# A change to a kernel

A Trainium2 kernel in Tile for eight cores. Each change is traced through the code before it is run; then its result is given, and at the end why.

## The inputs

From the reference program:

~~~python
D_MODEL = 2048
BATCH = 1
SEQ = 256
DEPTH = 2
N_MIXERS = 2
EPS = 1e-6
CONV_WIDTH = 4
SSD_EXPAND = 2
SSD_D_INNER = SSD_EXPAND * D_MODEL
SSD_HEAD_DIM = 64
SSD_HEADS = SSD_D_INNER // SSD_HEAD_DIM
SSD_GROUPS = 8
SSD_HEADS_PER_GROUP = SSD_HEADS // SSD_GROUPS
SSD_D_STATE = 128
SSD_CHUNK = 128
SSD_BC_WIDTH = SSD_GROUPS * SSD_D_STATE
SSD_CONV_DIM = SSD_D_INNER + 2 * SSD_BC_WIDTH
SSD_PROJ = SSD_D_INNER + SSD_CONV_DIM + SSD_HEADS
ML_D_INNER = 2 * D_MODEL
ML_HEADS = 8
ML_V_DIM = ML_D_INNER // ML_HEADS
ML_QK_DIM = ML_V_DIM // 2
ML_QK_WIDTH = 2 * ML_HEADS * ML_QK_DIM
ML_CHUNK = 64
ML_PROJ = ML_QK_WIDTH + 3 * ML_D_INNER + 2 * ML_HEADS
N_SSD = (DEPTH + 1) // 2
N_ML = DEPTH // 2
kernel_name = "hybrid_ssd_mlstm_adaln_trunk"
F32 = jnp.float32
~~~

The reference program's inputs, by name, type and shape, before any split over the cores:

~~~text
x: bfloat16 [1, 256, 2048]
c: bfloat16 [1, 2048]
norm_w: bfloat16 [2, 2048]
ada_w: bfloat16 [2, 2048, 6144]
ada_b: bfloat16 [2, 6144]
ssd_w_in: bfloat16 [1, 2048, 10304]
ssd_conv_w: bfloat16 [1, 4, 6144]
ssd_conv_b: bfloat16 [1, 6144]
ssd_dt_bias: bfloat16 [1, 64]
ssd_a_log: bfloat16 [1, 64]
ssd_d: bfloat16 [1, 64]
ssd_norm_w: bfloat16 [1, 4096]
ssd_w_out: bfloat16 [1, 4096, 2048]
ml_w_in: bfloat16 [1, 2048, 16400]
ml_conv_w: bfloat16 [1, 4, 4096]
ml_conv_b: bfloat16 [1, 4096]
ml_igate_b: bfloat16 [1, 8]
ml_fgate_b: bfloat16 [1, 8]
ml_norm_w: bfloat16 [1, 4096]
ml_w_out: bfloat16 [1, 4096, 2048]
final_norm_w: bfloat16 [2048]
~~~

## The kernel

This version passes the check below. Parts that the changes do not touch are left out, as marked.

~~~python
from concourse import mybir
import concourse.bass as bass
BF = mybir.dt.bfloat16
F32 = mybir.dt.float32
AF = mybir.ActivationFunctionType
ALU = mybir.AluOpType
AX = mybir.AxisListType
ALL = ("core_a", "core_b", "hbm")
GROUPS = [list(range(8))]
EPS = 1e-6
def input_shard_spec():
    return {
        "ssd_w_out": (None, ALL, None),
        "ml_w_out": (None, ALL, None),
        "ssd_norm_w": (None, ALL),
        "ml_norm_w": (None, ALL),
        "ssd_dt_bias": (None, ALL),
        "ssd_a_log": (None, ALL),
        "ssd_d": (None, ALL),
        "ml_igate_b": (None, ALL),
        "ml_fgate_b": (None, ALL),
    }
def kernel(tc, ins, outs):
# ... lines 24 to 32 left out
    with stack:
        cst = stack.enter_context(tc.sbuf_pool(name="cst", bufs=1))
        wp = stack.enter_context(tc.sbuf_pool(name="wp", bufs=12))
        psA = stack.enter_context(tc.psum_pool(name="psA", bufs=3))
        psM = stack.enter_context(tc.psum_pool(name="psM", bufs=2))
        psY = stack.enter_context(tc.psum_pool(name="psY", bufs=1))
        psS = stack.enter_context(tc.psum_pool(name="psS", bufs=2))
        def acc_t():
            return psA.tile([128, 4, 128], F32, name="acc")
        def mm_t():
            return psM.tile([128, 512], F32, name="mm")
        def sm_t():
            return psS.tile([128, 512], F32, name="sm")
        def wchunk():
            return wp.tile([128, 16, 256], BF, name="wch")
        def t_(shape, dt, name, tag=None):
            return cst.tile(shape, dt, name=name, tag=tag or name)
        def tt(out, a, b, op):
            return dve.tensor_tensor(out=out, in0=a, in1=b, op=op)
        def sts(out, a, s, op0, b, op1):
            return dve.scalar_tensor_tensor(out=out, in0=a, scalar=s, in1=b, op0=op0, op1=op1)
        ET = mybir.EngineType
        stack.enter_context(tc.manual_schedule(engines={ET.PE, ET.Activation, ET.DVE, ET.SP}))
        identf = t_([128, 128], F32, "identf")
# ... lines 57 to 59 left out
        onesb = t_([128, 128], BF, "onesb")
        dve.memset(onesb[:], 1.0)
        onesf = t_([128, 128], F32, "onesf")
# ... lines 63 to 65 left out
        tri = t_([128, 256], F32, "tri")
# ... lines 67 to 69 left out
        negm = t_([128, 128], BF, "negm")
# ... lines 71 to 73 left out
        i3 = t_([72, 8], BF, "i3")
# ... lines 75 to 79 left out
        a3 = t_([72, 256], BF, "a3")
# ... lines 81 to 90 left out
        def ada_bias(l):
            act.dma_start(out=rowsE[0:6, :],
                          in_=ab[l, :, ds(apid * 256, 256)].rearrange("s (j f) -> s j f", f=128))
        ada_bias(0)
        act.dma_start(out=rowsE[6:10, :], in_=ins["norm_w"][:, ds(apid * 256, 256)].rearrange("l (j f) -> l j f", f=128))
        brow = t_([1, 536], BF, "brow")
# ... lines 97 to 103 left out
        def load_ada(l, s, parts=4):
            w = wchunk()
            n = 16 // parts
            for h in range(parts):
                last = sp.dma_start(out=w[:, n * h:n * h + n, :],
                                    in_=ada[l][:, n * h:n * h + n, ds(pid * 256 + s * 2048, 256)])
            return w
# ... lines 111 to 117 left out
        pool.dma_start(out=brow[0:1, 24:536], in_=ins["ssd_conv_b"][0:1, ds(gpid * 512, 512)])
        pool.dma_start(out=rows[42:46, :], in_=ins["ssd_norm_w"].rearrange("l (j f) -> (l j) f", f=128))
        xo = t_([32, 2048], BF, "xo", "eBB")
        for h in range(2):
            pool.dma_start(out=xo[16 * h:16 * h + 16, :], in_=ins["x"][0, ds(gpid * 16 + 128 * h, 16), :])
        def dep(inst, on, sync, reason):
            nm = lambda x: getattr(x, "ins", x)
            tc.add_manual_dep(nm(inst), nm(on).name, mybir.DependencyInfo(
                mybir.DependencyClass.Sync if sync else mybir.DependencyClass.NoSync, mybir.DependencyReason.DATA), reason=reason)
        Wi = ins["ssd_w_in"][0].rearrange("(k p) c -> p k c", p=128)
        Wm = ins["ml_w_in"][0].rearrange("(k p) c -> p k c", p=128)
        w_dt = t_([128, 16, 8], BF, "w_dt")
        sp.dma_start(out=w_dt[:], in_=Wi[:, :, ds(pid * 8 + 10240, 8)])
        def load_cols(W, off, stride):
            w = wchunk()
            for h in range(4):
                lds.append(sp.dma_start(out=w[:, 4 * h:4 * h + 4, :], in_=W[:, 4 * h:4 * h + 4, ds(pid * stride + off, 256)]))
            return w
        lds = []
        w_x = [load_cols(Wi, 4096 + 256 * i, 512) for i in range(2)]
        ident = t_([128, 128], BF, "ident")
        dve.tensor_copy(ident[:], identf[:])
        tiny = t_([1, 2], F32, "tiny")
        def preload(f):
            act.activation(tiny[0:1, 0:1], nhalf[0:1, 0:1], f)
        cs = t_([16, 128], F32, "cs")
        act.activation(cs[:], crow[:], AF.Silu)
        ps = sm_t()
        pe.matmul(ps[:, 0:16], cs[:], identf[0:16, 0:16], start=True, stop=True)
        c2 = t_([128, 16, 2], BF, "c2")
        dve.tensor_copy(c2[:, :, 0], ps[:, 0:16])
        tt(c2[:, :, 1], ps[:, 0:16], c2[:, :, 0], ALU.subtract)
        def gemv(ps, off, w):
            for j in range(2):
                for k in range(16):
                    o = 2 * (off + j)
                    pe.matmul(ps[:, o:o + 2], w[:, k, j * 128:(j + 1) * 128], c2[:, k, :], start=(k == 0), stop=(k == 15))
        def exchange(dst, src, stream, **kw):
            with tc.collective(replica_groups=GROUPS, shared_outs=[dst], sems=1, stream=stream) as cc:
                inc = cc.remote_dma_broadcast_einops(dst, src, remote_sem=cc.sems[0], **kw)
                cc.wait_inc(cc.sems[0], inc, acquire=[dst])
                return cc.last_trigger
        def fold2(out, ps, n, bias):
            v = ps[:, 0:2 * n].rearrange("p (c two) -> p c two", two=2)
            tt(out, v[:, :, 0], bias, ALU.add)
            tt(out, out, v[:, :, 1], ALU.add)
        powx = []
        ssx = t_([128, 2], F32, "ssx")
        rx = t_([128, 2], F32, "rx")
        xTr = t_([128, 16, 256], BF, "xTr", "s2")
        xnT = [[t_([128, 8, 128], F32, "xnT%d%d" % (h, i), "n%d%d" % (h, i)) for i in range(2)] for h in range(2)]
        rbs = [t_([128, 128], F32, "rb%d" % h) for h in range(2)]
        def colscale(out, col, n=128):
            dg = t_([128, 128], F32, "dg")
            dve.tensor_scalar(out=dg[0:n, 0:n], in0=identf[0:n, 0:n], scalar1=col, scalar2=None, op0=ALU.mult)
            pe.matmul(out, onesf[0:n, :], dg[0:n, 0:n], start=True, stop=True)
        def x_square(h):
            junk = t_([128, 2048], BF, "junk", ("eAA", "eAB")[h])
            act.activation(junk[:], xt[h][:], AF.Square, accum_out=ssx[:, h:h + 1])
        def x_rstd(h):
            dve.tensor_scalar(out=ssx[:, h:h + 1], in0=ssx[:, h:h + 1], scalar1=1.0 / 2048, scalar2=EPS, op0=ALU.mult, op1=ALU.add)
            powx.append(pool.tensor_tensor(out=rx[:, h:h + 1], in0=ssx[:, h:h + 1], in1=nhalf[:], op=ALU.pow))
        def x_bcast(h):
            ps = sm_t()
            colscale(ps[:, 0:128], rx[:, h:h + 1])
            dve.tensor_copy(rbs[h][:], ps[:, 0:128])
        def x_tr(h, kk, eng):
            ps = mm_t()
            for k2 in range(4):
                k = 4 * kk + k2
                pe.matmul(ps[:, 128 * k2:128 * k2 + 128], xt[h][:, k * 128:k * 128 + 128], ident[:], start=True, stop=True)
            v = ps[:].rearrange("p (a b) -> p a b", a=4)
            o = xTr[:, 4 * kk:4 * kk + 4, 128 * h:128 * h + 128]
            if eng is act:
                act.copy(o, v)
            else:
                dve.tensor_copy(o, v)
        def x_norm(h, kks=range(4)):
            for kk in kks:
                tt(xnT[h][kk // 2][:, 4 * (kk % 2):4 * (kk % 2) + 4, :], xTr[:, 4 * kk:4 * kk + 4, 128 * h:128 * h + 128],
                   rbs[h][:].unsqueeze(1).to_broadcast([128, 4, 128]), ALU.mult)
        x_square(0)
        x_tr(0, 0, dve)
        x_tr(0, 1, dve)
        x_rstd(0)
        x_tr(0, 2, act)
        x_tr(0, 3, act)
        m0 = t_([128, 4], F32, "m0")
        M0 = t_([128, 8, 4], F32, "M0")
        ps = sm_t()
        pe.matmul(ps[:, 0:16], rowsE[:], ident[0:16, 0:16], start=True, stop=True)
        prm = t_([128, 16], F32, "prm")
        dve.tensor_copy(prm[:], ps[:, 0:16])
        psm = sm_t()
        gemv(psm, 2, w_sc0)
        gemv(psm, 0, w_sh0)
        fold2(m0[:], psm, 4, prm[:, 0:4])
        sts(m0[:, 2:4], m0[:, 2:4], 1.0, ALU.add, prm[:, 6:8], ALU.mult)
        trig0 = exchange(M0[:], m0[:], "m0", repeat="R p f -> S p R f")
        for p_ in powx:
            dep(trig0, p_, False, "token norms before the exchange")
        dep(lds[4], trig0, True, "loads behind the modulation exchange")
        x_bcast(0)
        x_square(1)
        x_rstd(1)
        x_norm(0)
        for b in range(3):
            dve.tensor_copy(i3[32 * b:32 * b + 8, :], ident[32 * b:32 * b + 8, 32 * b:32 * b + 8])
        sel8 = t_([8, 8, 16], BF, "sel8")
        dve.tensor_copy(sel8[:], ident[0:8, 0:8].unsqueeze(2).to_broadcast([8, 8, 16]))
        for kk in range(4):
            x_tr(1, kk, act)
        prsT = t_([128, 32], F32, "prs")
        prs = prsT[:]
        hb = t_([128, 24], F32, "hb")
        dgx = t_([128, 4, 4, 128], BF, "dgx", "dg_c")
        def prs_make():
            ps = sm_t()
            pe.matmul(ps[:, 0:32], rows[0:64, :], ident[0:64, 16:48], start=True, stop=True)
            pe.matmul(ps[:, 32:56], onesb[0:1, :], brow[0:1, 0:24], start=True, stop=True)
            dve.tensor_copy(prsT[:], ps[:, 0:32])
            dve.tensor_copy(hb[:], ps[:, 32:56])
        def dg_build(js, eng):
            return [eng.tensor_scalar(out=dgx[:, j, k, :], in0=ident[:], scalar1=prs[:, 4 * k + j:4 * k + j + 1], scalar2=None, op0=ALU.mult)
                    for j in js for k in range(4)]
        prs_make()
        for i_ in dg_build([0, 1, 2, 3], pool):
            dep(i_, powx[1], False, "token norms first")
        warm = psY.tile([128, 4, 128], F32, name="yps")
        def warm_up(n):
            for _ in range(n):
                pe.matmul(warm[:], ident[:], negm[:].unsqueeze(1).to_broadcast([128, 4, 128]), start=True, stop=True)
        warm_up(5)
        w_bc = wchunk()
        Wbc = Wi[:, :, 8192:10240].rearrange("p k (b c) -> p k b c", b=2)
        for hf in range(2):
            for b in range(2):
                sp.dma_start(out=w_bc[:, 8 * hf:8 * hf + 8, 128 * b:128 * b + 128], in_=Wbc[:, 8 * hf:8 * hf + 8, b, ds(pid * 128, 128)])
        w_z = [load_cols(Wi, 256 * i, 512) for i in range(2)]
        def load_wout(name):
            Wo = ins[name][0].rearrange("(k p) d -> p k d", p=128)
            res = []
            for i in range(2):
                w = wp.tile([128, 4, 1024], BF, name="wch")
                for h in range(4):
                    sp.dma_start(out=w[:, h, :], in_=Wo[:, h, 1024 * i:1024 * i + 1024])
                res.append(w)
            return res
        sp.dma_start(out=rows2[0:6, :], in_=ab[1, :, ds(pid * 256, 256)].rearrange("s (j f) -> s j f", f=128))
        for qk in range(2):
            sp.dma_start(out=rows2[6 + 8 * qk:14 + 8 * qk, :],
                           in_=ins["ml_conv_w"][0, :, ds(pid * 256 + 2048 * qk, 256)].rearrange("k (j f) -> k j f", f=128))
        mcb = ins["ml_conv_b"][0].rearrange("(q c) -> q c", q=2)
        sp.dma_start(out=rows2[22:26, :], in_=mcb[:, ds(pid * 256, 256)].rearrange("q (j f) -> q j f", f=128))
        sp.dma_start(out=rows2[26:30, :], in_=ins["ml_norm_w"].rearrange("l (j f) -> (l j) f", f=128))
        gbr = t_([1, 2], BF, "gbr")
        sp.dma_start(out=gbr[0:1, 0:1], in_=ins["ml_igate_b"][0:1, :])
        sp.dma_start(out=gbr[0:1, 1:2], in_=ins["ml_fgate_b"][0:1, :])
        w_o1 = load_wout("ssd_w_out")
        w_a1 = [load_ada(0, 2)] + [load_ada(1, s) for s in range(2)]
        iq = len(lds)
        w_q = load_cols(Wm, 0, 256)
        w_k = load_cols(Wm, 2048, 256)
        wgr = t_([128, 16, 16], BF, "wgr")
        sp.dma_start(out=wgr[:], in_=Wm[:, :, 16384:16400])
        w_v = [load_cols(Wm, 4096 + 256 * i, 512) for i in range(2)]
        w_og = [load_cols(Wm, 8192 + 256 * i, 512) for i in range(2)]
        w_mz = [load_cols(Wm, 12288 + 256 * i, 512) for i in range(2)]
        w_o2 = load_wout("ml_w_out")
        w_g1 = load_ada(1, 2)
        fnr = t_([8, 256], BF, "fnr")
        sp.dma_start(out=fnr[:], in_=ins["final_norm_w"].rearrange("(b f) -> b f", f=256))
        Abc = t_([128, 8], F32, "Abc")
        DI = t_([128, 8, 128], BF, "DI")
        def di_make():
            for h in range(8):
                dve.tensor_scalar(out=DI[:, h, :], in0=ident[:], scalar1=hb[:, 16 + h:17 + h], scalar2=None, op0=ALU.mult)
        xres = t_([128, 16, 32], BF, "xres")
        hT = [t_([128, 16, 128], BF, "hT_%d" % h, "hT%d" % h) for h in range(2)]
        def make_h(h, engs):
            for k in range(16):
                r, j = k // 2, k % 2
                o = hT[h][:, k, :]
                if engs[k % len(engs)] is act:
                    act.activation(o, xnT[h][k // 8][:, k % 8, :], AF.Identity, scale=M0[:, r, 2 + j:3 + j], bias=M0[:, r, j:j + 1])
                else:
                    dve.tensor_scalar(out=o, in0=xnT[h][k // 8][:, k % 8, :], scalar1=M0[:, r, 2 + j:3 + j],
                                      scalar2=M0[:, r, j:j + 1], op0=ALU.mult, op1=ALU.add)
        aW = t_([128, 16, 8], F32, "aW")
        aWb = t_([128, 2, 16, 8], BF, "aWb")
        sh2 = t_([128, 2, 16], BF, "sh2")
        tt(aW[:].rearrange("p (r j) c -> p r j c", j=2), w_dt[:].rearrange("p (r j) c -> p r j c", j=2),
           M0[:, :, 2:4].unsqueeze(3).to_broadcast([128, 8, 2, 8]), ALU.mult)
        dve.tensor_copy(aWb[:, 0], aW[:])
        tt(aWb[:, 1], aW[:], aWb[:, 0], ALU.subtract)
        dve.tensor_copy(sh2[:, 0, :].rearrange("p (r j) -> p r j", j=2), M0[:, :, 0:2])
        tt(sh2[:, 1, :].rearrange("p (r j) -> p r j", j=2), M0[:, :, 0:2], sh2[:, 0, :].rearrange("p (r j) -> p r j", j=2), ALU.subtract)
        make_h(0, [dve, dve, act])
        preload(AF.Softplus)
        def dt_mm():
            psd = sm_t()
            for t in range(2):
                for k in range(16):
                    for i in range(2):
                        pe.matmul(psd[:, 8 + 8 * t:16 + 8 * t], xTr[:, k, 128 * t:128 * t + 128], aWb[:, i, k, :],
                                  start=(k == 0 and i == 0), stop=(k == 15 and i == 1))
            for i in range(2):
                for k in range(16):
                    pe.matmul(psd[:, 0:8], sh2[:, i, k:k + 1].to_broadcast([128, 128]), w_dt[:, k, :],
                              start=(i == 0 and k == 0), stop=(i == 1 and k == 15))
            return psd
        dtb = t_([128, 8], F32, "dtb")
        dts = t_([128, 2, 8], F32, "dts")
        av = t_([128, 2, 8], F32, "av")
        nacs = t_([128, 2, 8], F32, "nacs")
        ares = t_([8, 2, 256], F32, "ares")
        amid = t_([8, 256], BF, "amid")
        def proj(w, h_of):
            ps = acc_t()
            for j in range(2):
                for k in range(16):
                    pe.matmul(ps[:, j, :], w[:, k, 128 * j:128 * j + 128], h_of(k), start=(k == 0), stop=(k == 15))
            return ps[:, 0:2, :]
        def h1(h):
            return lambda k: hT[h][:, k, :]
        bc = t_([128, 2, 256], BF, "bc")
        xs = t_([128, 2, 512], BF, "xs")
        xdt = t_([128, 2, 512], BF, "xdt")
        gTs = [t_([128, 4, 128], BF, "gT%d" % h) for h in range(2)]
        fbs = [t_([128, 128], F32, "fb%d" % h) for h in range(2)]
        Md = {}
        Ed = {}
        BLK = {"AA": (0, 0), "AB": (0, 1), "BB": (1, 1)}
        def dt_rest(psd):
            tt(dtb[:], psd[:, 0:8], hb[:, 0:8], ALU.add)
            for t in range(2):
                sts(dts[:, t, :], psd[:, 8 + 8 * t:16 + 8 * t], rx[:, t:t + 1], ALU.mult, dtb[:], ALU.add)
            act.activation(dts[:], dts[:], AF.Softplus)
            act.activation(Abc[:], hb[:, 8:16], AF.Exp)
        def av_make():
            sts(av[:], dts[:], -1.0, ALU.mult, Abc[:].unsqueeze(1).to_broadcast([128, 2, 8]), ALU.mult)
        def acs_mm():
            ps2 = sm_t()
            pe.matmul(ps2[0:8, 0:256], av[:, 0, :], tri[:], start=True, stop=False)
            pe.matmul(ps2[0:8, 128:256], av[:, 1, :], tri[:, 0:128], start=False, stop=True)
            ps = sm_t()
            pe.matmul(ps[:, 0:8], tri[:, 0:128], av[:, 0, :], start=True, stop=True)
            pe.matmul(ps[:, 8:16], tri[:, 0:128], av[:, 1, :], start=True, stop=False)
            pe.matmul(ps[:, 8:16], onesf[:], av[:, 0, :], start=False, stop=True)
            dve.tensor_copy(a3[0:8, :], ps2[0:8, 0:256])
            tt(ares[:, 0, :], ps2[0:8, 0:256], a3[0:8, :], ALU.subtract)
            dve.tensor_copy(amid[:], ares[:, 0, :])
            dve.tensor_copy(a3[32:40, :], ares[:, 0, :])
            tt(ares[:, 1, :], ares[:, 0, :], amid[:], ALU.subtract)
            dve.tensor_copy(a3[64:72, :], ares[:, 1, :])
            dve.tensor_scalar(out=nacs[:], in0=ps[:, 0:16].rearrange("p (t h) -> p t h", t=2), scalar1=-1.0,
                              scalar2=None, op0=ALU.mult)
        def e_blk(nm):
            sb, tb = BLK[nm]
            E_ = t_([128, 8, 128], F32, "E" + nm, "e" + nm)
            for q in range(2):
                ps = mm_t()
                for i in range(4):
                    h = 4 * q + i
                    pe.matmul(ps[:, 128 * i:128 * i + 128], i3[:, h:h + 1].to_broadcast([72, 128]), a3[:, 128 * tb:128 * tb + 128],
                              start=(i == 0), stop=(i == 3 and sb != tb), skip_group_check=True)
                if sb == tb:
                    pe.matmul(ps[:].rearrange("p (a b) -> p a b", a=4), ident[:], negm[:].unsqueeze(1).to_broadcast([128, 4, 128]),
                              start=False, stop=True, skip_group_check=True)
                for i in range(4):
                    h = 4 * q + i
                    act.activation(E_[:, h, :], ps[:, 128 * i:128 * i + 128], AF.Exp, bias=nacs[:, sb, h:h + 1])
            Ed[nm] = E_
        def xres_make():
            ps = mm_t()
            for k in range(16):
                pe.matmul(ps[:, 32 * k:32 * k + 32], xo[:, 128 * k:128 * k + 128], ident[0:32, 0:32], start=True, stop=True)
            act.copy(xres[:].rearrange("p a b -> p (a b)"), ps[:])
        def rms_col(pcol, extra=None):
            col = t_([128, 1], F32, "rcol")
            if extra is None:
                dve.tensor_scalar(out=col[:], in0=pcol, scalar1=1.0 / 512, scalar2=EPS, op0=ALU.mult, op1=ALU.add)
            else:
                sts(col[:], pcol, 1.0 / 512, ALU.mult, extra, ALU.add)
            pool.tensor_tensor(out=col[:], in0=col[:], in1=nhalf[:], op=ALU.pow)
            return col
        def conv(out, src, t0, w, b):
            dve.tensor_scalar(out=out[0], in0=src[0][:, t0:t0 + 128], scalar1=w[0][0], scalar2=b[0], op0=ALU.mult, op1=ALU.add)
            dve.tensor_scalar(out=out[1], in0=src[1][:, t0:t0 + 128], scalar1=w[1][0], scalar2=b[1], op0=ALU.mult, op1=ALU.add)
            for k in range(1, 4):
                for i in range(2):
                    sts(out[i], src[i][:, t0 + k:t0 + k + 128], w[i][k], ALU.mult, out[i], ALU.add)
        def s_x(i, h):
            ps = proj(w_x[i], h1(h))
            act.copy(xpre[:, 2 * i:2 * i + 2, 3 + 128 * h:131 + 128 * h], ps)
        def s_xconv(h):
            t0 = 128 * h
            pc = mm_t()
            pe.matmul(pc[:], onesb[0:1, :], brow[0:1, 24:536], start=True, stop=False, skip_group_check=True)
            for j in range(4):
                for k in range(4):
                    pe.matmul(pc[:, 128 * j:128 * j + 128], xpre[:, j, t0 + k:t0 + k + 128], dgx[:, j, k, :],
                              start=False, stop=(j == 3 and k == 3), skip_group_check=True)
            act.activation(xs[:, h, :], pc[:], AF.Silu)
        def s_xdt(h):
            tt(xdt[:, h, :].rearrange("p (h c) -> p h c", h=8), xs[:, h, :].rearrange("p (h c) -> p h c", h=8),
               dts[:, h, :].unsqueeze(2).to_broadcast([128, 8, 64]), ALU.mult)
        def s_bc(h):
            t0 = 128 * h
            ps = proj(w_bc, h1(h))
            act.copy(xpre[:, 4:6, 3 + t0:131 + t0], ps)
        def s_bcconv(h):
            t0 = 128 * h
            cv = t_([128, 2, 128], F32, "cvb")
            conv([cv[:, b, :] for b in range(2)], [xpre[:, 4 + b] for b in range(2)], t0,
                 [[prs[:, 16 + 4 * b + k:17 + 4 * b + k] for k in range(4)] for b in range(2)], [prs[:, 24 + b:25 + b] for b in range(2)])
            act.activation(bc[:, :, t0:t0 + 128], cv[:], AF.Silu)
        def s_cb(h):
            t0 = 128 * h
            for nm in (["AA"] if h == 0 else ["AB", "BB"]):
                sb = BLK[nm][0]
                pc = mm_t()
                pe.matmul(pc[:, 0:128], bc[:, 0, 128 * sb:128 * sb + 128], bc[:, 1, t0:t0 + 128], start=True, stop=True)
                cb = t_([128, 128], F32, "cb" + nm)
                dve.tensor_copy(cb[:], pc[:, 0:128])
                M = t_([128, 8, 128], BF, "M" + nm)
                for q in range(2):
                    tt(M[:, 4 * q:4 * q + 4, :], Ed[nm][:, 4 * q:4 * q + 4, :], cb[:].unsqueeze(1).to_broadcast([128, 4, 128]), ALU.mult)
                Md[nm] = M
        st = {}
        def s_y(h):
            yps = psY.tile([128, 4, 128], F32, name="yps")
            st["y"] = yps
            for j in range(4):
                for hh in range(2):
                    hd = 2 * j + hh
                    o = yps[64 * hh:64 * hh + 64, j, :]
                    c = slice(64 * hd, 64 * hd + 64)
                    pe.matmul(o, xs[:, h, c], DI[:, hd, :], start=True, stop=False, skip_group_check=True)
                    if h == 0:
                        pe.matmul(o, xdt[:, 0, c], Md["AA"][:, hd, :], start=False, stop=True, skip_group_check=True)
                    else:
                        pe.matmul(o, xdt[:, 0, c], Md["AB"][:, hd, :], start=False, stop=False, skip_group_check=True)
                        pe.matmul(o, xdt[:, 1, c], Md["BB"][:, hd, :], start=False, stop=True, skip_group_check=True)
        def s_z(i, h):
            st["z%d%d" % (i, h)] = proj(w_z[i], h1(h))
        def s_gate(i, h):
            if i == 0:
                st["sz"] = t_([128, 4, 128], F32, "sz")
                st["sq"] = t_([128, 4, 128], BF, "sq")
                st["pss"] = sm_t()
            sz, sq, pss, yps = st["sz"], st["sq"], st["pss"], st["y"]
            s = slice(2 * i, 2 * i + 2)
            act.activation(sz[:, s, :], st["z%d%d" % (i, h)], AF.Silu)
            tt(sz[:, s, :], yps[:, s, :], sz[:, s, :], ALU.mult)
            act.activation(sq[:, s, :], sz[:, s, :], AF.Square)
            tt(gTs[h][:, s, :], sz[:, s, :], prs[:, 26 + 2 * i:28 + 2 * i].unsqueeze(2).to_broadcast([128, 2, 128]), ALU.mult)
        def s_ss(i):
            for j in range(2 * i, 2 * i + 2):
                pe.matmul(st["pss"][:, 0:1], st["sq"][:, j, :], onesb[:, 0:1], start=(j == 0), stop=(j == 3))
        def fscale(fb, extra=None):
            col = rms_col(st["pss"][:, 0:1], extra)
            dg = t_([128, 128], F32, "dg")
            dve.tensor_scalar(out=dg[:], in0=identf[:], scalar1=col[:], scalar2=None, op0=ALU.mult)
            return dg
        def fbcast(fb, dg):
            pb = sm_t()
            pe.matmul(pb[:, 0:128], onesf[:], dg[:], start=True, stop=True)
            dve.tensor_copy(fb[:], pb[:, 0:128])
        obfs = {}
        def o_mm(w_o, y, kk):
            ps = acc_t()
            for k2 in range(4):
                k = 4 * kk + k2
                w = w_o[k // 8]
                c = (k % 8) * 128
                for j in range(4):
                    pe.matmul(ps[:, k2, :], w[:, j, c:c + 128], y[:, j, :], start=(j == 0), stop=(j == 3))
            return ps
        def o_ev(ps, fb, kk):
            if kk == 0:
                st["obf"] = t_([128, 8, 16, 16], BF, "obf", "n00")
            tt(st["obf"][:, :, 4 * kk:4 * kk + 4, :].rearrange("p s k t -> p k s t"),
               ps[:].rearrange("p k (s t) -> p k s t", s=8),
               fb[:].rearrange("p (s t) -> p s t", s=8).unsqueeze(1).to_broadcast([128, 4, 8, 16]), ALU.mult)
        def o_send(tag):
            rcv = t_([128, 8, 256], BF, "rcv", "n01")
            exchange(rcv[:], st["obf"][:].rearrange("p s k t -> p s (k t)"), tag, rearrange="R p S f -> S p R f")
            return rcv
        def o_sum(rcv, tag, on_pe):
            if not on_pe:
                sm = t_([128, 256], F32, "psum_" + tag, "rsum")
                dve.tensor_reduce(out=sm[:], in_=rcv[:].rearrange("p r f -> p f r"), axis=AX.X, op=ALU.add)
                return sm[:]
            ps = mm_t()
            for r in range(8):
                pe.matmul(ps[:, 0:256], ident[:], rcv[:, r, :], start=(r == 0), stop=(r == 7))
            return ps[:, 0:256]
        mg = t_([128, 2], F32, "mg")
        MG = t_([128, 8, 2], F32, "MG")
# ... lines 518 to 524 left out
        def v4(ap):
            return ap.rearrange("p (r j) t -> p r j t", r=8)
        def v3(ap):
            return ap.rearrange("p a b -> p (a b)")
        def mf(M):
            return M.unsqueeze(3).to_broadcast([128, 8, 2, 16])
        def prm2_make():
            ps = sm_t()
            pe.matmul(ps[:, 0:32], rows2[:], ident[0:64, 0:32], start=True, stop=True)
            p2 = t_([128, 32], F32, "prm2")
            dve.tensor_copy(p2[:], ps[:, 0:32])
            return p2
        def mod_gate0():
            ps = sm_t()
            gemv(ps, 0, w_a1[0])
            fold2(mg[:], ps, 2, prm[:, 4:6])
            exchange(MG[:], mg[:], "mg", repeat="R p f -> S p R f")
        def mod_1(i):
            if i == 0:
                st["pm"] = sm_t()
            gemv(st["pm"], 2 * i, w_a1[1 + i])
            if i == 1:
                fold2(m1[:], st["pm"], 4, prm2[:, 0:4])
                sts(m1[:, 2:4], m1[:, 2:4], 1.0, ALU.add, prm[:, 8:10], ALU.mult)
                tr = exchange(M1[:], m1[:], "m1", repeat="R p f -> S p R f")
                dep(lds[iq], tr, True, "loads behind the exchange")
        def b_x1(h, P1):
            X = x1[h]
            tt(v4(X[:]), P1.rearrange("p (r j t) -> p r j t", r=8, j=2), mf(MG[:]), ALU.mult)
            tt(X[:], X[:], xres[:, :, 16 * h:16 * h + 16], ALU.add)
            sqo = t_([128, 16, 16], BF, "sqo")
            act.activation(sqo[:], X[:], AF.Square)
            st["sqo"] = sqo
        def b_ss():
            pss = sm_t()
            for k in range(16):
                pe.matmul(pss[0:16, 0:1], st["sqo"][:, k, :], onesb[:, 0:1], start=(k == 0), stop=(k == 15))
            col = t_([16, 1], F32, "col16")
            dve.tensor_scalar(out=col[:], in0=pss[0:16, 0:1], scalar1=1.0 / 2048, scalar2=EPS, op0=ALU.mult, op1=ALU.add)
            pool.tensor_tensor(out=col[:], in0=col[:], in1=nhalf[0:16, :], op=ALU.pow)
            st["col"] = col
        def b_h2(h):
            xa = t_([128, 16, 16], F32, "xa")
            pb = sm_t()
            colscale(pb[:, 0:16], st["col"][:], 16)
            tt(xa[:], x1[h][:], pb[:, 0:16].unsqueeze(1).to_broadcast([128, 16, 16]), ALU.mult)
            hown = t_([128, 16, 16], BF, "hown")
            tt(v4(xa[:]), v4(xa[:]), mf(M1[:, :, 2:4]), ALU.mult)
            tt(v4(hown[:]), v4(xa[:]), mf(M1[:, :, 0:2]), ALU.add)
            tr = exchange(hT2[:, h], v3(hown[:]), "h2%d" % h, repeat="R p f -> S p R f")
            if h == 0:
                dep(lds[iq + 4], tr, True, "loads behind the exchange")
            for k in range(0, 16, 2):
                pool.tensor_copy(hT2n[:, k:k + 2, 128 * h:128 * h + 128].rearrange("p k (r t) -> p k r t", r=8),
                                 hT2[:, h, :, 16 * k:16 * k + 32].rearrange("p r (k t) -> p k r t", k=2))
        s_x(0, 0)
        psd = dt_mm()
        x_bcast(1)
        x_norm(1)
        dt_rest(psd)
        s_x(1, 0)
        make_h(1, [dve, dve, act])
        xres_make()
        av_make()
        s_x(0, 1)
        acs_mm()
        s_bc(0)
        e_blk("AA")
        e_blk("AB")
        di_make()
        s_x(1, 1)
        e_blk("BB")
        preload(AF.Silu)
        s_bcconv(0)
        s_xconv(0)
        s_xdt(0)
        s_z(0, 0)
        s_cb(0)
        s_z(1, 0)
        s_y(0)
        s_gate(0, 0)
        s_gate(1, 0)
        s_bc(1)
        s_ss(0)
        s_ss(1)
        dg = fscale(fbs[0])
        s_bcconv(1)
        s_xconv(1)
        s_xdt(1)
        p0 = o_mm(w_o1, gTs[0], 0)
        fbcast(fbs[0], dg)
        for kk in range(4):
            o_ev(p0, fbs[0], kk)
            if kk < 3:
                p0 = o_mm(w_o1, gTs[0], kk + 1)
        rcvA = o_send("x1a")
        s_cb(1)
# ... lines 622 to 632 left out
        dg = fscale(fbs[1])
        P1A = o_sum(rcvA, "x1a", False)
        b_x1(0, P1A)
        p0 = o_mm(w_o1, gTs[1], 0)
# ... lines 637 to 650 left out
        gb = t_([128, 2], F32, "gb")
        ps = sm_t()
        pe.matmul(ps[:, 0:2], onesb[0:1, :], gbr[0:1, :], start=True, stop=True)
        dve.tensor_copy(gb[:], ps[:, 0:2])
        dve.tensor_scalar(out=gb[:, 1:2], in0=gb[:, 1:2], scalar1=-1.0, scalar2=None, op0=ALU.mult)
        gcol = t_([128, 2, 2], F32, "gcol")
        uc = t_([128, 2], F32, "uc")
# ... lines 658 to 660 left out
        EE = {nm: t_([128, 128], F32, "EE" + nm) for nm in BLK}
        PP = {nm: t_([128, 128], BF, "PP" + nm) for nm in BLK}
# ... lines 663 to 670 left out
        def h2(h):
            return lambda k: hT2[:, h, :, 16 * k:16 * k + 16]
        def nms(h):
            return ["AA"] if h == 0 else ["AB", "BB"]
        def m_qk(i, h):
            t0 = 128 * h
            ps = proj((w_q, w_k)[i], h2(h))
            act.copy(qpre[:, 2 * i:2 * i + 2, 3 + t0:131 + t0], ps)
        def m_gates(h):
            t0 = 128 * h
            pg = sm_t()
            for k in range(16):
                pe.matmul(pg[:, 0:2], hT2n[:, k, t0:t0 + 128], wg[:, k, :], start=(k == 0), stop=(k == 15))
            dve.tensor_scalar(out=gcol[:, h, 0:1], in0=pg[:, 0:1], scalar1=gb[:, 0:1], scalar2=None, op0=ALU.add)
            act.activation(gcol[:, h, 1:2], pg[:, 1:2], AF.Softplus, scale=-1.0, bias=gb[:, 1:2])
        def m_scan(h):
            pr = sm_t()
            pe.matmul(pr[0:1, 0:128], gcol[:, h, 1:2], tri[:, 0:128], start=True, stop=False)
            if h:
                pe.matmul(pr[0:1, 0:128], gcol[:, 0, 1:2], onesf[:], start=False, stop=False)
            pe.matmul(pr[0:1, 0:128], gcol[:, h, 0:1], identf[:], start=False, stop=True)
            pe.matmul(pr[0:1, 128:256], gcol[:, h, 1:2], tri[:, 0:128], start=True, stop=(h == 0))
            if h:
                pe.matmul(pr[0:1, 128:256], gcol[:, 0, 1:2], onesf[:], start=False, stop=True)
# ... lines 695 to 703 left out
        def m_E(h):
            pE = sm_t()
            for i, nm in enumerate(nms(h)):
                diag = BLK[nm][0] == BLK[nm][1]
                o = pE[:, 128 * i:128 * i + 128]
                pe.matmul(o, onesf[0:1, :], nMt[:, h, :], start=True, stop=not diag, skip_group_check=True)
                if diag:
                    pe.matmul(o, ident[:], negm[:], start=False, stop=True, skip_group_check=True)
            pe.matmul(pE[:, 256:257], nFM[:, h, :], onesf[0:1, 0:1], start=True, stop=True)
            for i, nm in enumerate(nms(h)):
                act.activation(EE[nm][:], pE[:, 128 * i:128 * i + 128], AF.Exp, bias=uc[:, BLK[nm][0]:BLK[nm][0] + 1])
            act.activation(em[:, h:h + 1], pE[:, 256:257], AF.Exp)
        def m_conv(h, ii):
            t0 = 128 * h
            if ii[0] == 0:
                st["cv"] = t_([128, 4, 128], F32, "cvq")
            col = lambda i, k: prm2[:, 6 + 8 * (i // 2) + 2 * k + i % 2:7 + 8 * (i // 2) + 2 * k + i % 2]
            conv([st["cv"][:, i, :] for i in ii], [qpre[:, i] for i in ii], t0,
                 [[col(i, k) for k in range(4)] for i in ii], [prm2[:, 22 + i:23 + i] for i in ii])
        def m_silu(h):
            t0 = 128 * h
            act.activation(qkT[:, :, t0:t0 + 128], st["cv"][:], AF.Silu)
        def m_S(h):
            t0 = 128 * h
            pS = mm_t()
            for i, nm in enumerate(nms(h)):
                sb = BLK[nm][0]
                for j in range(2):
                    pe.matmul(pS[:, 128 * i:128 * i + 128], qkT[:, 2 + j, 128 * sb:128 * sb + 128], qkT[:, j, t0:t0 + 128],
                              start=(j == 0), stop=(j == 1))
            for i, nm in enumerate(nms(h)):
                sts(PP[nm][:], pS[:, 128 * i:128 * i + 128], 1.0 / 16, ALU.mult, EE[nm][:], ALU.mult)
        def m_v(i, h):
            t0 = 128 * h
            ps = acc_t()
            for k in range(16):
                pe.matmul(ps[:, 0:2, :].rearrange("p a b -> p (a b)"), hT2n[:, k, t0:t0 + 128], w_v[i][:, k, :], start=(k == 0), stop=(k == 15))
            act.mul(vb[:, h, 256 * i:256 * i + 256], ps[:, 0:2, :].rearrange("p a b -> p (a b)"), 0.5)
        def m_num(h):
# ... lines 743 to 746 left out
            nps = psY.tile([128, 4, 128], F32, name="yps")
# ... lines 748 to 757 left out
        def m_om(i, h):
            st["o%d%d" % (i, h)] = proj(w_og[i], h2(h))
        def m_o(i, h):
            if i == 0:
                st["og"] = t_([128, 4, 128], F32, "og", "sz")
                st["gn%d" % h] = t_([128, 4, 128], F32, "gn%d" % h, ("MBB", "eAB")[h])
                st["sq"] = t_([128, 4, 128], BF, "sq")
                st["pss"] = sm_t()
            og, gn, sq = st["og"], st["gn%d" % h], st["sq"]
            s = slice(2 * i, 2 * i + 2)
            act.activation(og[:, s, :], st["o%d%d" % (i, h)], AF.Tanh, scale=0.5)
            sts(v3(og[:, s, :]), v3(og[:, s, :]), 1.0, ALU.add, v3(st["n"][:, s, :]), ALU.mult)
            act.activation(sq[:, s, :], og[:, s, :], AF.Square)
            tt(gn[:, s, :], og[:, s, :], prm2[:, 26 + 2 * i:28 + 2 * i].unsqueeze(2).to_broadcast([128, 2, 128]), ALU.mult)
        def m_z(i, h):
            if i == 0:
                st["szm"] = t_([128, 4, 128], F32, "szm", "eAA")
            s = slice(2 * i, 2 * i + 2)
            ps = proj(w_mz[i], h2(h))
            act.activation(st["szm"][:, s, :], ps, AF.Silu)
            tt(yTs[h][:, s, :], st["gn%d" % h][:, s, :], st["szm"][:, s, :], ALU.mult)
        def mod_2():
            ps = sm_t()
            gemv(ps, 0, w_g1)
            fold2(m2[:], ps, 2, prm2[:, 4:6])
            exchange(M2[:], m2[:], "m2", repeat="R p f -> S p R f")
# ... lines 784 to 786 left out
        def f_x2(h, P2):
            X = t_([128, 16, 16], F32, "x2", "eBB")
# ... lines 789 to 815 left out
        def f_send(h):
            exchange(fin[h][:], st["fo"][:], "fin%d" % h, repeat="R p f -> S p R f")
        def f_out(h):
            for b in range(8):
                (sp if b % 2 == 0 else act).dma_start(out=ov[h, b], in_=fin[h][16 * b:16 * b + 16, :, :])
# ... lines 821 to 861 left out
        for kk in range(4):
# ... lines 863 to 870 left out
        ps = sm_t()
# ... lines 872 to 884 left out
        for kk in range(1, 4):
# ... lines 886 to 895 left out
~~~

## The check

Each version is built for the chip and then run in the instruction-level simulator with its race detector on. The run must end, and the outputs must be finite and agree with the reference within bounds. A version can fail by a data race, a semaphore race, a deadlock, NaN or inf, wrong values, a read of memory that it has not written, or a refusal by the build. The simulator fills memory that was never written with NaN and refuses most reads of bytes that still belong to an earlier tile. Tile gives a tile its slot at its first write; tiles of one tag take their slots in the order in which the code first writes them, while other ready work may be reordered; a deadlock over slots is found when the kernel is built.

## Change 1, to the kernel above

~~~diff
--- before.py
+++ after.py
@@ -210,33 +210,38 @@
         dve.tensor_copy(prm[:], ps[:, 0:16])
         psm = sm_t()
         gemv(psm, 2, w_sc0)
+        x_bcast(0)
         gemv(psm, 0, w_sh0)
+        x_norm(0, [0, 1])
         fold2(m0[:], psm, 4, prm[:, 0:4])
         sts(m0[:, 2:4], m0[:, 2:4], 1.0, ALU.add, prm[:, 6:8], ALU.mult)
         trig0 = exchange(M0[:], m0[:], "m0", repeat="R p f -> S p R f")
         for p_ in powx:
             dep(trig0, p_, False, "token norms before the exchange")
-        dep(lds[4], trig0, True, "loads behind the modulation exchange")
-        x_bcast(0)
+        dep(lds[2], trig0, True, "loads behind the modulation exchange")
         x_square(1)
         x_rstd(1)
-        x_norm(0)
+        x_norm(0, [2, 3])
         for b in range(3):
             dve.tensor_copy(i3[32 * b:32 * b + 8, :], ident[32 * b:32 * b + 8, 32 * b:32 * b + 8])
         sel8 = t_([8, 8, 16], BF, "sel8")
         dve.tensor_copy(sel8[:], ident[0:8, 0:8].unsqueeze(2).to_broadcast([8, 8, 16]))
-        for kk in range(4):
+        for kk in range(2):
             x_tr(1, kk, act)
         prsT = t_([128, 32], F32, "prs")
         prs = prsT[:]
-        hb = t_([128, 24], F32, "hb")
+        hb = t_([128, 8], F32, "hb")
+        hcol = t_([8, 2], F32, "hcol")
         dgx = t_([128, 4, 4, 128], BF, "dgx", "dg_c")
         def prs_make():
             ps = sm_t()
             pe.matmul(ps[:, 0:32], rows[0:64, :], ident[0:64, 16:48], start=True, stop=True)
-            pe.matmul(ps[:, 32:56], onesb[0:1, :], brow[0:1, 0:24], start=True, stop=True)
+            pe.matmul(ps[:, 32:40], onesb[0:1, :], brow[0:1, 16:24], start=True, stop=True)
+            for i in range(2):
+                pe.matmul(ps[0:8, 40 + i:41 + i], brow[0:1, 8 * i:8 * i + 8], onesb[0:1, 0:1], start=True, stop=True)
             dve.tensor_copy(prsT[:], ps[:, 0:32])
-            dve.tensor_copy(hb[:], ps[:, 32:56])
+            dve.tensor_copy(hb[:], ps[:, 32:40])
+            dve.tensor_copy(hcol[:], ps[0:8, 40:42])
         def dg_build(js, eng):
             return [eng.tensor_scalar(out=dgx[:, j, k, :], in0=ident[:], scalar1=prs[:, 4 * k + j:4 * k + j + 1], scalar2=None, op0=ALU.mult)
                     for j in js for k in range(4)]
@@ -247,7 +252,7 @@
         def warm_up(n):
             for _ in range(n):
                 pe.matmul(warm[:], ident[:], negm[:].unsqueeze(1).to_broadcast([128, 4, 128]), start=True, stop=True)
-        warm_up(5)
+        warm_up(4)
         w_bc = wchunk()
         Wbc = Wi[:, :, 8192:10240].rearrange("p k (b c) -> p k b c", b=2)
         for hf in range(2):
@@ -287,51 +292,57 @@
         w_g1 = load_ada(1, 2)
         fnr = t_([8, 256], BF, "fnr")
         sp.dma_start(out=fnr[:], in_=ins["final_norm_w"].rearrange("(b f) -> b f", f=256))
-        Abc = t_([128, 8], F32, "Abc")
+        Acol = t_([8, 1], F32, "Acol")
         DI = t_([128, 8, 128], BF, "DI")
         def di_make():
             for h in range(8):
-                dve.tensor_scalar(out=DI[:, h, :], in0=ident[:], scalar1=hb[:, 16 + h:17 + h], scalar2=None, op0=ALU.mult)
+                dve.tensor_scalar(out=DI[:, h, :], in0=ident[:], scalar1=hb[:, h:h + 1], scalar2=None, op0=ALU.mult)
         xres = t_([128, 16, 32], BF, "xres")
         hT = [t_([128, 16, 128], BF, "hT_%d" % h, "hT%d" % h) for h in range(2)]
         def make_h(h, engs):
             for k in range(16):
+                eng = engs[k % len(engs)]
                 r, j = k // 2, k % 2
                 o = hT[h][:, k, :]
-                if engs[k % len(engs)] is act:
+                if eng is act:
                     act.activation(o, xnT[h][k // 8][:, k % 8, :], AF.Identity, scale=M0[:, r, 2 + j:3 + j], bias=M0[:, r, j:j + 1])
                 else:
-                    dve.tensor_scalar(out=o, in0=xnT[h][k // 8][:, k % 8, :], scalar1=M0[:, r, 2 + j:3 + j],
+                    eng.tensor_scalar(out=o, in0=xnT[h][k // 8][:, k % 8, :], scalar1=M0[:, r, 2 + j:3 + j],
                                       scalar2=M0[:, r, j:j + 1], op0=ALU.mult, op1=ALU.add)
-        aW = t_([128, 16, 8], F32, "aW")
-        aWb = t_([128, 2, 16, 8], BF, "aWb")
-        sh2 = t_([128, 2, 16], BF, "sh2")
+        aW = t_([128, 16, 8], F32, "aW", "sqo")
+        aWb = t_([128, 16, 40], BF, "aWb", "xdt")
+        sh2 = t_([128, 16, 2], BF, "sh2")
         tt(aW[:].rearrange("p (r j) c -> p r j c", j=2), w_dt[:].rearrange("p (r j) c -> p r j c", j=2),
            M0[:, :, 2:4].unsqueeze(3).to_broadcast([128, 8, 2, 8]), ALU.mult)
-        dve.tensor_copy(aWb[:, 0], aW[:])
-        tt(aWb[:, 1], aW[:], aWb[:, 0], ALU.subtract)
-        dve.tensor_copy(sh2[:, 0, :].rearrange("p (r j) -> p r j", j=2), M0[:, :, 0:2])
-        tt(sh2[:, 1, :].rearrange("p (r j) -> p r j", j=2), M0[:, :, 0:2], sh2[:, 0, :].rearrange("p (r j) -> p r j", j=2), ALU.subtract)
-        make_h(0, [dve, dve, act])
+        HE = [dve, act, dve, act, dve, dve, act, dve, pool, act, dve, pool, dve, act, dve, pool]
+        make_h(0, HE)
+        dve.memset(aWb[:], 0.0)
+        dve.tensor_copy(aWb[:, :, 0:8], aW[:])
+        tt(aWb[:, :, 32:40], aW[:], aWb[:, :, 0:8], ALU.subtract)
+        dve.tensor_copy(sh2[:, :, 0].rearrange("p (r j) -> p r j", j=2), M0[:, :, 0:2])
+        tt(sh2[:, :, 1].rearrange("p (r j) -> p r j", j=2), M0[:, :, 0:2], sh2[:, :, 0].rearrange("p (r j) -> p r j", j=2), ALU.subtract)
         preload(AF.Softplus)
         def dt_mm():
             psd = sm_t()
-            for t in range(2):
-                for k in range(16):
-                    for i in range(2):
-                        pe.matmul(psd[:, 8 + 8 * t:16 + 8 * t], xTr[:, k, 128 * t:128 * t + 128], aWb[:, i, k, :],
-                                  start=(k == 0 and i == 0), stop=(k == 15 and i == 1))
-            for i in range(2):
-                for k in range(16):
-                    pe.matmul(psd[:, 0:8], sh2[:, i, k:k + 1].to_broadcast([128, 128]), w_dt[:, k, :],
-                              start=(i == 0 and k == 0), stop=(i == 1 and k == 15))
-            return psd
-        dtb = t_([128, 8], F32, "dtb")
+            psc = sm_t()
+            for k in range(16):
+                pe.matmul(psd[0:40, 0:256], aWb[:, k, :], xTr[:, k, :], start=(k == 0), stop=(k == 15))
+            for k in range(16):
+                pe.matmul(psc[0:8, 0:2], w_dt[:, k, :], sh2[:, k, :], start=(k == 0), stop=(k == 15))
+            return psd, psc
+        dtc = t_([8, 1], F32, "dtc")
+        dlo = t_([8, 256], F32, "dlo", "rsum")
+        dtr = t_([8, 256], F32, "dtr", "cvb")
+        avr = t_([8, 256], F32, "avr", "x1_0")
+        acs = t_([8, 256], F32, "acs", "x1_1")
+        ones8 = t_([8, 256], F32, "ones8", "xa")
+        dve.memset(ones8[:], 1.0)
+        negi = t_([8, 8], F32, "negi")
+        dve.tensor_scalar(out=negi[:], in0=identf[0:8, 0:8], scalar1=-1.0, scalar2=None, op0=ALU.mult)
         dts = t_([128, 2, 8], F32, "dts")
-        av = t_([128, 2, 8], F32, "av")
-        nacs = t_([128, 2, 8], F32, "nacs")
-        ares = t_([8, 2, 256], F32, "ares")
         amid = t_([8, 256], BF, "amid")
+        ares = t_([8, 2, 256], F32, "ares", "cvq")
+        na3 = t_([72, 256], BF, "na3", "xb")
         def proj(w, h_of):
             ps = acc_t()
             for j in range(2):
@@ -348,45 +359,46 @@
         Md = {}
         Ed = {}
         BLK = {"AA": (0, 0), "AB": (0, 1), "BB": (1, 1)}
-        def dt_rest(psd):
-            tt(dtb[:], psd[:, 0:8], hb[:, 0:8], ALU.add)
+        def dt_rest(psd, psc):
+            act.copy(dlo[:], psd[32:40, 0:256])
+            tt(dtc[:], psc[0:8, 0:1], hcol[:, 0:1], ALU.add)
+            tt(dtc[:], psc[0:8, 1:2], dtc[:], ALU.add)
+            tt(dlo[:], psd[0:8, 0:256], dlo[:], ALU.add)
             for t in range(2):
-                sts(dts[:, t, :], psd[:, 8 + 8 * t:16 + 8 * t], rx[:, t:t + 1], ALU.mult, dtb[:], ALU.add)
-            act.activation(dts[:], dts[:], AF.Softplus)
-            act.activation(Abc[:], hb[:, 8:16], AF.Exp)
+                tt(dlo[:, 128 * t:128 * t + 128], dlo[:, 128 * t:128 * t + 128], rbs[t][0:8, :], ALU.mult)
+            act.activation(dtr[:], dlo[:], AF.Softplus, bias=dtc[:])
+            act.activation(Acol[:], hcol[:, 1:2], AF.Exp)
         def av_make():
-            sts(av[:], dts[:], -1.0, ALU.mult, Abc[:].unsqueeze(1).to_broadcast([128, 2, 8]), ALU.mult)
-        def acs_mm():
-            ps2 = sm_t()
-            pe.matmul(ps2[0:8, 0:256], av[:, 0, :], tri[:], start=True, stop=False)
-            pe.matmul(ps2[0:8, 128:256], av[:, 1, :], tri[:, 0:128], start=False, stop=True)
-            ps = sm_t()
-            pe.matmul(ps[:, 0:8], tri[:, 0:128], av[:, 0, :], start=True, stop=True)
-            pe.matmul(ps[:, 8:16], tri[:, 0:128], av[:, 1, :], start=True, stop=False)
-            pe.matmul(ps[:, 8:16], onesf[:], av[:, 0, :], start=False, stop=True)
-            dve.tensor_copy(a3[0:8, :], ps2[0:8, 0:256])
-            tt(ares[:, 0, :], ps2[0:8, 0:256], a3[0:8, :], ALU.subtract)
+            dve.tensor_scalar(out=avr[:], in0=dtr[:], scalar1=Acol[:], scalar2=-1.0, op0=ALU.mult, op1=ALU.mult)
+            dve.tensor_tensor_scan(out=acs[:], data0=ones8[:], data1=avr[:], initial=0.0, op0=ALU.mult, op1=ALU.add)
+            dve.tensor_copy(a3[0:8, :], acs[:])
+            tt(ares[:, 0, :], acs[:], a3[0:8, :], ALU.subtract)
             dve.tensor_copy(amid[:], ares[:, 0, :])
             dve.tensor_copy(a3[32:40, :], ares[:, 0, :])
             tt(ares[:, 1, :], ares[:, 0, :], amid[:], ALU.subtract)
             dve.tensor_copy(a3[64:72, :], ares[:, 1, :])
-            dve.tensor_scalar(out=nacs[:], in0=ps[:, 0:16].rearrange("p (t h) -> p t h", t=2), scalar1=-1.0,
-                              scalar2=None, op0=ALU.mult)
+            dve.tensor_scalar(out=na3[:], in0=a3[:], scalar1=-1.0, scalar2=None, op0=ALU.mult)
+        def dts_make():
+            ps = sm_t()
+            for t in range(2):
+                pe.matmul(ps[:, 8 * t:8 * t + 8], dtr[:, 128 * t:128 * t + 128], identf[0:8, 0:8], start=True, stop=True)
+            dve.tensor_copy(dts[:], ps[:, 0:16].rearrange("p (t h) -> p t h", t=2))
         def e_blk(nm):
             sb, tb = BLK[nm]
             E_ = t_([128, 8, 128], F32, "E" + nm, "e" + nm)
             for q in range(2):
                 ps = mm_t()
+                v = ps[:].rearrange("p (a b) -> p a b", a=4)
+                pe.matmul(v, na3[:, 128 * sb:128 * sb + 128], i3[:, 4 * q:4 * q + 4].unsqueeze(2).to_broadcast([72, 4, 128]),
+                          start=True, stop=False, skip_group_check=True)
                 for i in range(4):
                     h = 4 * q + i
-                    pe.matmul(ps[:, 128 * i:128 * i + 128], i3[:, h:h + 1].to_broadcast([72, 128]), a3[:, 128 * tb:128 * tb + 128],
-                              start=(i == 0), stop=(i == 3 and sb != tb), skip_group_check=True)
+                    pe.matmul(v[:, i, :], i3[:, h:h + 1].to_broadcast([72, 128]), a3[:, 128 * tb:128 * tb + 128],
+                              start=False, stop=(i == 3 and sb != tb), skip_group_check=True)
                 if sb == tb:
-                    pe.matmul(ps[:].rearrange("p (a b) -> p a b", a=4), ident[:], negm[:].unsqueeze(1).to_broadcast([128, 4, 128]),
+                    pe.matmul(v, ident[:], negm[:].unsqueeze(1).to_broadcast([128, 4, 128]),
                               start=False, stop=True, skip_group_check=True)
-                for i in range(4):
-                    h = 4 * q + i
-                    act.activation(E_[:, h, :], ps[:, 128 * i:128 * i + 128], AF.Exp, bias=nacs[:, sb, h:h + 1])
+                act.activation(E_[:, 4 * q:4 * q + 4, :], v, AF.Exp)
             Ed[nm] = E_
         def xres_make():
             ps = mm_t()
@@ -578,24 +590,26 @@
                 pool.tensor_copy(hT2n[:, k:k + 2, 128 * h:128 * h + 128].rearrange("p k (r t) -> p k r t", r=8),
                                  hT2[:, h, :, 16 * k:16 * k + 32].rearrange("p r (k t) -> p k r t", k=2))
         s_x(0, 0)
-        psd = dt_mm()
+        for kk in range(2, 4):
+            x_tr(1, kk, act)
         x_bcast(1)
+        psd, psc = dt_mm()
         x_norm(1)
-        dt_rest(psd)
+        dt_rest(psd, psc)
         s_x(1, 0)
-        make_h(1, [dve, dve, act])
         xres_make()
+        make_h(1, HE)
         av_make()
         s_x(0, 1)
-        acs_mm()
+        e_blk("AA")
         s_bc(0)
-        e_blk("AA")
+        dts_make()
         e_blk("AB")
-        di_make()
+        e_blk("BB")
         s_x(1, 1)
-        e_blk("BB")
         preload(AF.Silu)
         s_bcconv(0)
+        di_make()
         s_xconv(0)
         s_xdt(0)
         s_z(0, 0)
~~~

### Trace

Step 1. Inventory, in diff order.
- `x_bcast(0)` moves between the two gemvs (psS tag `sm`, `dg`, `rbs[0]`). `x_norm(0)` is split into [0, 1] and [2, 3].
- The Sync dep moves from `lds[4]` to `lds[2]`.
- `x_tr(1, ..)` is split: kk 0, 1 early, kk 2, 3 after `s_x(0, 0)`.
- `hb` shrinks to [128, 8]. New `hcol` [8, 2]; `prs_make` uses PSUM columns 32:42.
- `warm_up(4)`; `Acol` replaces `Abc`; `di_make` indexes `hb[:, h:h + 1]` and is called later.
- `make_h` takes `HE`, which includes `pool`.
- `aW` takes tag sqo, `aWb` [128,16,40] tag xdt, `sh2` becomes [128,16,2].
- `dt_mm` yields `psd[0:40, 0:256]` and `psc[0:8, 0:2]`.
- New tiles: dlo (rsum), dtr (cvb), avr (x1_0), acs (x1_1), ones8 (xa), ares (cvq), na3 (xb), negi, dtc.
- `dt_rest`, `av_make` (a scan) and `e_blk` are rewritten, and `dts_make` is new; the main sequence is reordered.

Step 2. Can the early `x_bcast(0)` lock psS (bufs=2)? The `sm` order is: ps for `prm`, psm, then the broadcast's ps. The first is freed by `dve.tensor_copy(prm[:], ps[:, 0:16])`, which precedes on DVE and needs only PE work already issued. So the third tile takes that slot while psm stays open. `rx[:, 0:1]` comes from Pool's pow in `x_rstd(0)`, written earlier. DVE then runs dg, the rbs copy, `x_norm` and fold2; PE runs gemv, colscale and gemv. Neither waits for something behind its own position. Each psm column group finishes at k = 15 before the next start, and the broadcast uses another bank, so no partial sum loses its bits.

Step 3. `x_norm(0, [0, 1])` reads `xTr` blocks 0 and 1, evacuated by DVE, and fills `xnT[0][0]`. Trips 2 and 3 fill `xnT[0][1]` from the ACT copies before `make_h(0, HE)`. All four blocks have a writer.

Step 4. Could `dep(lds[2], trig0, True, ...)` form a cycle? At that point `lds` holds 8 entries, and entry 2 is the third quarter of `w_x[0]`. The SP queue stalls there until the trigger. The trigger needs m0, hence w_sc0, w_sh0 and rowsE. The rowsE loads shown are on ACT; the ada loads are in left-out lines before `lds = []`, so on SP they come first. `w_dt` is also loaded before. The first reader of `w_x[0]` is `s_x(0, 0)`, after the exchange on PE. No cycle shows.

Step 5. `hcol`: i = 0 gives `brow[0:1, 0:8]` transposed at column 40, i = 1 gives `brow[0:1, 8:16]` at 41. The old code used 0:8 as the dt bias, 8:16 under Exp and 16:24 in `di_make`. The new `hb` carries 16:24, so `hb[:, h:h + 1]` is the same number. Each matmul is a one-shot group on its own columns, and each copy reads only written columns. `di_make` runs before `s_y(0)`, the first reader of DI.

Step 6. Is Pool legal in `make_h`? `HE` has 16 entries, with pool at k = 8, 11, 15. The operands are xnT, M0 and hT, all SBUF, so the Trainium skill's ban on GpSimd touching PSUM is not met. `dg_build` already runs `pool.tensor_scalar` with a per-partition scalar; the second pointer scalar is also an fp32 column of M0. Pool is outside the manual schedule, but xnT, M0 and hT are tiles whose dependencies are tracked, so PE's `s_x` waits for all writers.

Step 7. `dt_mm`. aWb is memset whole, then 0:8 gets the high part and 32:40 the residue, so no stationary column is unwritten. For k = 0, 7, 15 the lhsT is [128, 40] and rhs `xTr[:, k, :]` [128, 256]; output is 40 partitions by 1 KiB, inside one bank. It reads token half 1 for every k: kk 0, 1 were copied early and kk 2, 3 are now issued before `dt_mm` on PE, their ACT copies depending only on earlier PE work. psc is `w_dt[:, k, :]` against `sh2[:, k, :]`, giving [8, 2]. psd and psc occupy both psS slots; the previous holders, the prs tile and the `x_bcast(1)` tile, are freed by DVE copies not behind `dt_mm`.

Step 8. `dt_rest`: does ACT reading `psd[32:40]` meet DVE reading `psd[0:8]` in that bank? They are different quadrants, and the DVE line `tt(dlo[:], psd[0:8, 0:256], dlo[:], ALU.add)` also needs ACT's result, so it is ordered. Each DVE instruction has at most one PSUM tensor input. Start partition 32 to 0 is a quadrant-aligned shift, like the existing copy of ares into `a3[32:40]`. `rbs[t][0:8, :]` holds rx along the free axis, since colscale sums a diagonal through ones; `rbs[1]` is written by `x_bcast(1)` beforehand. The unscaled shift term enters through dtc as bias, both columns added. The value equals the old psd·rx + dtb.

Step 9. The scan: state = 1·state + avr from 0.0 over 256 tokens. The old matmul pair summed chunk 0 wholly into the second half through `tri[:, 128:256]` and added chunk 1's prefix, so the cumulative sum matches. All inputs are SBUF fp32 [8, 256] from partition 0, and ones8 was memset earlier. The Trainium skill lists `tensor_tensor_scan` among VectorE instructions; its keyword names are not stated there.

Step 10. `e_blk`. First matmul: na3 [72, 128] against i3 columns 4q..4q+3 broadcast to 4×128 = 512 columns, giving −acs[h, s] over the whole bank with start. Then four matmuls without start add acs[h, t], and diagonal blocks add negm. Because the first matmul sets bits on all 512 columns, the later ones add. For q = 1, i = 3, h = 7: column 7 of i3 and `v[:, 3, :]`, consistent. The gaps 8:32 and 40:64 of a3 are set in left-out lines; the old matmul already contracted all 72 rows, so a gap left unwritten would have failed the old version too. na3 negates the full tile after `a3[64:72]` is written. The bias column is correctly gone from Exp.

Step 11. Borrowed tags, bufs=1. aWb is last read in `dt_mm`, and xdt first written in `s_xdt(0)`. dtr is last read by PE in `dts_make`, and cvb first written in `s_bcconv(0)`, later. dlo ends at Softplus, before rsum. ones8, acs, avr and ares end in `av_make`, before `b_h2`, `b_x1` and `m_conv`. aW ends before sqo. Sizes match: 1024 B for dtr and cvb, 2048 B for ares and cvq. Tag xb is defined in left-out lines, so its other holder cannot be checked. `xo` (eBB) is read by `xres_make` before `e_blk("BB")`.

Step 12. Does `dts_make` deadlock? Its PSUM slot needs psd or psc freed, which `dt_rest` did. PE transposes dtr [8, 128] with `identf[0:8, 0:8]`, and DVE writes dts, ahead of `s_xdt(0)`. ACT's order of s_x copy, Exps, s_bc copy follows PE's order. negi is never read, which harms nothing.

Step 13. No printed line yields a fault. The riskiest access is dtr in cvb's slot across PE, closed by `dts_make()` standing before `s_bcconv(0)`; remaining doubt is the hidden xb tag and builder acceptance of the scan. The forecast is that the version should pass.

Verdict before the run: it passes the check (chance of passing: 82 in 100).

### Result

The version passed the check.

## Why change 1 passed

A near version deadlocked:

~~~text
concourse.bass_interp.DeadlockException: Deadlock detected!
Tile rcv_1542 (needed by I-1544, InstRemoteDMABroadcastHostgenTriggerAnt from kernel.py::156) is waiting for a slot of tag 'n01' of pool 'cst' (bufs=1); all of that tag's slots are held by rcv_1170.
Tile EBB_812 (needed by I-820, InstActivation from kernel.py::401) is waiting for a slot of tag 'eBB' of pool 'cst' (bufs=1); all of that tag's slots are held by xo_180.
Tile mm_863 (needed by I-864, InstMatmult from kernel.py::406) is waiting for a slot of tag 'mm' (without tag= or offset=, a tile's tag is its name) of pool 'psM' (bufs=2); all of that tag's slots are held by mm_813, mm_821.
[cut]
~~~

From that version to this one:

~~~diff
--- before.py
+++ after.py
@@ -598,4 +598,5 @@
         dt_rest(psd, psc)
         s_x(1, 0)
+        xres_make()
         make_h(1, HE)
         av_make()
@@ -607,5 +608,4 @@
         e_blk("BB")
         s_x(1, 1)
-        xres_make()
         preload(AF.Silu)
         s_bcconv(0)
~~~

The easiest place to break was the single slot of tag `eBB`. `xo` holds it from the prologue, and its last reader is the matmul loop in `xres_make`: `xo[:, 128 * k:128 * k + 128]`. `e_blk("BB")` needs that slot for `E_`, first written by `act.activation(E_[:, 4 * q:4 * q + 4, :], v, AF.Exp)`.

In this version `xres_make()` stands right after `s_x(1, 0)`, before every `e_blk`, so the slot is free by then.

The near version called `xres_make()` after `e_blk("BB")` and `s_x(1, 1)`. Its message shows the result: `EBB_812` waits for tag `eBB`, held by `xo_180`. The loop's two `mm` tiles, `mm_813` and `mm_821`, cannot be evacuated because the Exp of `mm_813` is the instruction that waits, and the Exp of `mm_821` stands behind it on Activation. `mm_863`, needed by the matmul at line 406, which by the diff's line numbers is the one in `xres_make`, waits for those two, and only its matmuls would release `xo`. That closes the cycle. PE, Activation and DVE are under `manual_schedule`, where the written order likely stands, so nothing moved `xres_make` ahead.

The message's `n01` line, `rcv_1542` behind `rcv_1170`, is likely downstream of this stall. The rule comes from the checker's statement on slots and from the message.

On a chip. No chip run of this version is shown, and a pass in the simulator leaves that open.

The trace in hindsight. The forecast was right. Step 11 decided it: "`xo` (eBB) is read by `xres_make` before `e_blk("BB")`", though it did not follow what the reverse order would do.

Recounted: step 4, "At that point `lds` holds 8 entries". `lds` is filled only by `load_cols`; `lds.append` runs four times per call, and two calls for `w_x` give 8. That stands. Recounts also hold: `hcol` columns 40 and 41, pool at k = 8, 11, 15, 1024 B for dtr and cvb, 2048 B for ares and cvq.

One item of step 1 is false: it lists `ares` among the new tiles, but the old version already had `ares = t_([8, 2, 256], F32, "ares")`, and the change only gives it tag `cvq`. 

Step 4 rested on left-out lines for the ada loads, step 10 for the gaps of a3, step 11 for tag xb. The pass settles the xb sharing and the builder's acceptance of the scan, for this checker.

To carry over. When a change under a manual schedule moves a block that holds the last read of a bufs=1 tile, find the next tile of that tag and check that the last read is issued before its first write. Check also whether that read needs a PSUM slot which the waiting writer must free.
